# Dense feed-forward of layer 0: the hidden activations are produced already transposed, without the PE transposes through PSUM bank 6

A Trainium2 kernel in raw Bass, reviewed for correctness before it was run.

## The reference

~~~python
import jax, jax.numpy as jnp
from jax import lax
import numpy as np
D_MODEL = 1024
BATCH = 1
SEQ = 256
DEPTH = 2
N_HEADS = 16
HEAD_DIM = D_MODEL // N_HEADS
N_MIXERS = 2
DILATED_GROUPS = ((128, 1), (512, 4), (2048, 16))
N_DIL_GROUPS = len(DILATED_GROUPS)
N_KV_HEADS = 4
Q_PER_KV = N_HEADS // N_KV_HEADS
Q_BLOCK = 128
GRID_W = 64
ROPE_THETA = 10000.0
D_FF = (7 * D_MODEL) // 2
N_EXPERTS = 8
TOP_K = 2
N_MOD = 6
EPS = 1e-6
NEG_INF = -1e30
kernel_name = 'hybrid_dilated_axial_moe_encoder'
def rms_norm(x, g):
    xf = x.astype(jnp.float32)
    y = xf * lax.rsqrt(jnp.mean(xf * xf, axis=-1, keepdims=True) + EPS)
    return (y * g.astype(jnp.float32)).astype(x.dtype)
def modulate(x, g, shift, scale):
    return rms_norm(x, g) * (1 + scale[:, None, :]) + shift[:, None, :]
def alibi_slopes(n):
    return jnp.exp2(-8.0 * jnp.arange(1, n + 1, dtype=jnp.float32) / n)
def dilated_window_attention(q, k, v, window, dilation, slopes):
    B, T, H, dh = q.shape
    n_side = window // (2 * dilation)
    blk = n_side
    L = T // dilation
    nb = -(-L // blk)
    Lp = nb * blk
    def split(a):
        a = a.reshape(B, L, dilation, H, dh).transpose(0, 2, 3, 1, 4)
        return jnp.pad(a, ((0, 0), (0, 0), (0, 0), (0, Lp - L), (0, 0)))
    def band(a):
        ap = jnp.pad(a, ((0, 0), (0, 0), (0, 0), (blk, blk), (0, 0)))
        ap = ap.reshape(B, dilation, H, nb + 2, blk, dh)
        return jnp.concatenate([ap[:, :, :, :-2], ap[:, :, :, 1:-1], ap[:, :, :, 2:]], axis=4)
    qb = split(q).reshape(B, dilation, H, nb, blk, dh)
    kb = band(split(k))
    vb = band(split(v))
    a = jnp.arange(blk)
    b = jnp.arange(3 * blk)
    i = jnp.arange(nb)
    rel = b[None, :] - blk - a[:, None]
    u_key = (i[:, None] - 1) * blk + b[None, :]
    valid = (jnp.abs(rel) <= n_side)[None] & ((u_key >= 0) & (u_key < L))[:, None, :]
    bias = -slopes[:, None, None] * (dilation * jnp.abs(rel)).astype(jnp.float32)
    s = jnp.einsum('brhnqd,brhnkd->brhnqk', qb, kb, preferred_element_type=jnp.float32) * (dh ** -0.5)
    s = jnp.where(valid, s + bias[:, None], NEG_INF)
    m = jnp.max(s, axis=-1, keepdims=True)
    p = jnp.exp(s - m)
    den = jnp.sum(p, axis=-1)
    o = jnp.einsum('brhnqk,brhnkd->brhnqd', p.astype(vb.dtype), vb,
                   preferred_element_type=jnp.float32) / den[..., None]
    lse = m[..., 0] + jnp.log(den)
    o = o.reshape(B, dilation, H, Lp, dh)[:, :, :, :L].transpose(0, 3, 1, 2, 4).reshape(B, T, H, dh)
    lse = lse.reshape(B, dilation, H, Lp)[:, :, :, :L].transpose(0, 3, 1, 2).reshape(B, T, H)
    return o, lse
def dilated_mixer(h, w_in, w_out):
    B, T, D = h.shape
    slopes = alibi_slopes(N_HEADS)
    outs, lses = [], []
    for g, (window, dilation) in enumerate(DILATED_GROUPS):
        qkv = (h @ w_in[:, g * 3 * D:(g + 1) * 3 * D]).reshape(B, T, 3, N_HEADS, HEAD_DIM)
        o, lse = dilated_window_attention(qkv[:, :, 0], qkv[:, :, 1], qkv[:, :, 2], window, dilation, slopes)
        outs.append(o)
        lses.append(lse)
    wts = jax.nn.softmax(jnp.stack(lses, axis=0), axis=0)
    o = jnp.sum(wts[..., None] * jnp.stack(outs, axis=0), axis=0)
    return o.reshape(B, T, D).astype(h.dtype) @ w_out
def rope_1d(x, pos):
    half = x.shape[-1] // 2
    freqs = ROPE_THETA ** (-jnp.arange(half, dtype=jnp.float32) / half)
    ang = pos[:, None] * freqs[None, :]
    cos = jnp.cos(ang)[None, :, None, :]
    sin = jnp.sin(ang)[None, :, None, :]
    x1, x2 = x[..., :half], x[..., half:]
    return jnp.concatenate([x1 * cos - x2 * sin, x1 * sin + x2 * cos], axis=-1)
def axial_rope(x):
    B, T, H, dh = x.shape
    rows = T // GRID_W
    row = jnp.broadcast_to(jnp.arange(rows, dtype=jnp.float32)[:, None], (rows, GRID_W)).reshape(T)
    col = jnp.broadcast_to(jnp.arange(GRID_W, dtype=jnp.float32)[None, :], (rows, GRID_W)).reshape(T)
    xf = x.astype(jnp.float32)
    r = dh // 2
    return jnp.concatenate([rope_1d(xf[..., :r], row), rope_1d(xf[..., r:], col)], axis=-1).astype(x.dtype)
def axial_gqa_mixer(h, w_in, q_norm_g, k_norm_g, w_out):
    B, T, D = h.shape
    kv_w = N_KV_HEADS * HEAD_DIM
    proj = h @ w_in
    q = proj[..., :D].reshape(B, T, N_HEADS, HEAD_DIM)
    k = proj[..., D:D + kv_w].reshape(B, T, N_KV_HEADS, HEAD_DIM)
    v = proj[..., D + kv_w:].reshape(B, T, N_KV_HEADS, HEAD_DIM)
    q = axial_rope(rms_norm(q, q_norm_g))
    k = axial_rope(rms_norm(k, k_norm_g))
    nq = T // Q_BLOCK
    qb = q.reshape(B, nq, Q_BLOCK, N_KV_HEADS, Q_PER_KV, HEAD_DIM).transpose(1, 0, 2, 3, 4, 5)
    scale = HEAD_DIM ** -0.5
    def attend(q_blk):
        s = jnp.einsum('bqkgd,bskd->bkgqs', q_blk, k, preferred_element_type=jnp.float32) * scale
        p = jax.nn.softmax(s, axis=-1)
        return jnp.einsum('bkgqs,bskd->bqkgd', p.astype(v.dtype), v)
    o = lax.map(attend, qb)
    o = o.transpose(1, 0, 2, 3, 4, 5).reshape(B, T, D)
    return o @ w_out
def swiglu(h, w_gate, w_up, w_down):
    return (jax.nn.silu(h @ w_gate) * (h @ w_up)) @ w_down
def moe_swiglu(h, router_w, w_gate, w_up, w_down):
    logits = (h @ router_w).astype(jnp.float32)
    top_val, top_idx = lax.top_k(logits, TOP_K)
    top_w = jax.nn.softmax(top_val, axis=-1)
    gates = jnp.sum(jax.nn.one_hot(top_idx, N_EXPERTS, dtype=jnp.float32) * top_w[..., None], axis=-2)
    gates = gates.astype(h.dtype)
    y = jnp.zeros_like(h)
    for e in range(N_EXPERTS):
        y = y + gates[..., e:e + 1] * swiglu(h, w_gate[e], w_up[e], w_down[e])
    return y
def setup_inputs(seed: int = 0) -> dict:
    key = jax.random.key(seed)
    ks = jax.random.split(key, 18)
    f32 = jnp.float32
    D = D_MODEL
    def nrm(k, shape, fan_in):
        return jax.random.normal(k, shape, f32) * (fan_in ** -0.5)
    return {
        'x': jax.random.normal(ks[0], (BATCH, SEQ, D), f32),
        'c': jax.random.normal(ks[1], (BATCH, D), f32),
        'mod_w': nrm(ks[2], (DEPTH, D, N_MOD * D), D),
        'mod_b': 0.02 * jax.random.normal(ks[3], (DEPTH, N_MOD * D), f32),
        'norm_g': 1.0 + 0.02 * jax.random.normal(ks[4], (DEPTH, 4, D), f32),
        'l0_w_in': nrm(ks[5], (D, N_DIL_GROUPS * 3 * D), D),
        'l0_w_out': nrm(ks[6], (D, D), D),
        'l0_ffn_w_gate': nrm(ks[7], (D, D_FF), D),
        'l0_ffn_w_up': nrm(ks[8], (D, D_FF), D),
        'l0_ffn_w_down': nrm(ks[9], (D_FF, D), D_FF),
        'l1_w_in': nrm(ks[10], (D, D + 2 * N_KV_HEADS * HEAD_DIM), D),
        'l1_q_norm_g': 1.0 + 0.02 * jax.random.normal(ks[11], (HEAD_DIM,), f32),
        'l1_k_norm_g': 1.0 + 0.02 * jax.random.normal(ks[12], (HEAD_DIM,), f32),
        'l1_w_out': nrm(ks[13], (D, D), D),
        'l1_router_w': nrm(ks[14], (D, N_EXPERTS), D),
        'l1_exp_w_gate': nrm(ks[15], (N_EXPERTS, D, D_FF), D),
        'l1_exp_w_up': nrm(ks[16], (N_EXPERTS, D, D_FF), D),
        'l1_exp_w_down': nrm(ks[17], (N_EXPERTS, D_FF, D), D_FF),
    }
def reference(x, c, mod_w, mod_b, norm_g, l0_w_in, l0_w_out, l0_ffn_w_gate, l0_ffn_w_up, l0_ffn_w_down,
              l1_w_in, l1_q_norm_g, l1_k_norm_g, l1_w_out, l1_router_w, l1_exp_w_gate, l1_exp_w_up,
              l1_exp_w_down):
    mixers = (
        lambda h: dilated_mixer(h, l0_w_in, l0_w_out),
        lambda h: axial_gqa_mixer(h, l1_w_in, l1_q_norm_g, l1_k_norm_g, l1_w_out),
    )
    channel_mixers = (
        lambda h: swiglu(h, l0_ffn_w_gate, l0_ffn_w_up, l0_ffn_w_down),
        lambda h: moe_swiglu(h, l1_router_w, l1_exp_w_gate, l1_exp_w_up, l1_exp_w_down),
    )
    c_act = jax.nn.silu(c)
    for i in range(DEPTH):
        mod = c_act @ mod_w[i] + mod_b[i]
        sh_a, sc_a, g_a, sh_f, sc_f, g_f = jnp.split(mod, N_MOD, axis=-1)
        y = mixers[i % N_MIXERS](modulate(x, norm_g[i, 0], sh_a, sc_a))
        x = x + g_a[:, None, :] * rms_norm(y, norm_g[i, 1])
        y = channel_mixers[i % 2](modulate(x, norm_g[i, 2], sh_f, sc_f))
        x = x + g_f[:, None, :] * rms_norm(y, norm_g[i, 3])
    return x
_drawn_inputs = setup_inputs
def setup_inputs(seed=0):
    import zlib
    import numpy as np
    out = dict(_drawn_inputs(seed))
    spreads = {}
    factors = {'l1_q_norm_g': 3.654, 'l1_k_norm_g': 3.653}
    for name, (base, spread) in spreads.items():
        noise = np.random.default_rng([zlib.crc32(name.encode()), seed]).standard_normal(out[name].shape)
        drawn = base * np.exp(spread * noise) if base else spread * noise
        out[name] = __import__('jax').numpy.asarray(drawn.astype(out[name].dtype))
    for name, factor in factors.items():
        out[name] = (out[name] * factor).astype(out[name].dtype)
    return out
~~~

## The kernel before

This version passed the check below.

Parts that the change does not touch are left out, as marked.

~~~python
from contextlib import ExitStack
import numpy as np
import concourse.bass as bass
from concourse import mybir
F32 = mybir.dt.float32
F32R = mybir.dt.float32r
BF16 = mybir.dt.bfloat16
I32 = mybir.dt.int32
ALU = mybir.AluOpType
ACT = mybir.ActivationFunctionType
AX = mybir.AxisListType.X
DGE_RING = 3072
VECTORS = 4 * 16
SETUP = 19 * 16
R_CHOSEN = 13
R_DIFF = 14
ROPE_TILE = 7
ROPE_END = 1 + 5 * ROPE_TILE
P = 128
D = 1024
T = 256
NT = T // P
KC = D // P
NH = 16
DH = D // NH
NKV = 4
NG = 3
DILATIONS = (1, 4, 16)
SIDE = 64
FF = 3584
NE = 8
NEXTRA = 3
NPASS = NE + NEXTRA
GRID_W = 64
EPS = 1e-6
BIG = 1e30
BANK = 512
RAW = 6
SPL = 3
MRAW = 4
TILE = 2048
M_QKV = 0
N_QKV_HALF = NG * 3 * 2
M_WO0 = M_QKV + 2 * N_QKV_HALF
M_FFN = M_WO0 + 4
NHALF = FF // 256
M_IN1 = M_FFN + 3 * NHALF
N_IN1 = 6
V_FFN = 6
M_WO1 = M_IN1 + N_IN1
M_MOE = M_WO1 + 4
NF = FF // 512
N_PASS = 6 * NF
SCATTER_BANKS = (2, 3, 7, 5)
C_ID, C_ONE, C_UP, C_IOTA, C_DESC, C_EI, C_COS, C_SIN, C_DIST = 0, 128, 256, 384, 512, 520, 528, 656, 784
SEEN = T + 2 * P
NCONST = C_DIST + NT * SEEN
# ... lines 58 to 88 left out
def build(nc, dram, out):
    ctx = ExitStack()
    with ctx:
        def sb(name, shape, dt=F32):
            return ctx.enter_context(nc.sbuf_tensor(name, shape, dt))
        def sem(name):
            return ctx.enter_context(nc.semaphore(name))
# ... lines 96 to 122 left out
        QT = arena[:, 0:3072].rearrange("p (g j t) -> p g j t", g=NG, j=4)
        KT = arena[:, 3072:6144].rearrange("p (g j t) -> p g j t", g=NG, j=4)
        V0 = arena[:, 6144:9216].rearrange("p (t g c) -> p t g c", t=NT, g=NG)
        SB = [b.rearrange("p (r k) -> p r k", r=2) for b in (arena[:, 9216:10240], arena[:, 10240:11264], gb[:, :])]
        PT = arena[:, 11264:13312].rearrange("p (b r k) -> p b r k", b=2, r=2)
# ... lines 128 to 157 left out
        R = {name: 16 * n for n, name in enumerate((
            "L", "eq", "cand", "oh1", "l2", "oh2", "mask", "gate", "rank", "tmp", "tmp2", "gt2", "pair"))}
        R_S = 16 * len(R)
        R_M1, R_F, R_M2, R_D, R_E, R_G1, R_G2, R_F2 = (R_S + 2 * n for n in range(8))
        R_OVF = R_S + 16
        R_CUM = R_S + 24
# ... lines 164 to 167 left out
        ps = ctx.enter_context(nc.psum_tensor("ps", [P, 8 * BANK], F32))
# ... lines 169 to 254 left out
        def _(sp):
            def fetch(s, rr, src, dims):
                waits(sp, lo_done, s - RAW + 1 + 6 * rr)
                k, n = dims
                sp.dma_start(raw[s % RAW][:, :].rearrange("p (k n) -> p k n", k=k), src).then_inc(landed[s % RAW], 16)
            def columns(w, c0, n=256):
                return w[:, bass.ds(c0, n)].rearrange("(k p) c -> p k c", p=P)
# ... lines 262 to 333 left out
        def _(pool):
            def fetch_vector(layer, v):
                for kc in range(KC):
                    waits(pool, mod_used, 48 * layer + 8 * v + kc - MRAW + 1)
                    src = dram["mod_w"][layer, kc * P:(kc + 1) * P, bass.ds(v * D, D)]
                    pool.dma_start(mraw[kc % MRAW][:, :], src).then_inc(mod_landed[kc % MRAW], 16)
            fetch_vector(0, 0)
            with pool.Fori(1, 6) as v:
# ... lines 342 to 345 left out
        def _(act):
            def high(s, rr=0):
                act.wait_ge(landed[s % RAW], 16 * (s // RAW + 1) + 16 * rr)
                waits(act, w_used, s - SPL + 1 + 6 * rr)
                act.activation(whi[s % SPL][:, :], raw[s % RAW][:, :], ACT.Copy).then_inc(hi_done, 1)
            def squares(c, srcs, wait_for=None):
                act.activation(warm[:, :], ones[:, 0:1], ACT.Sqrt)
# ... lines 353 to 358 left out
                act.activation(rstd[:, c, :], rms[:, c, :], ACT.Sqrt).then_inc(sqrt_done, 1)
            def modulated(k, split=True):
                act.wait_ge(acol_done, k + 1)
                for q in range(2):
# ... lines 363 to 368 left out
                if split:
                    for q in range(4):
# ... lines 371 to 374 left out
                        act.activation(ahi[:, 2 * q:2 * q + 2, :], ht[:, 2 * q:2 * q + 2, :],
                                       ACT.Copy).then_inc(ahi_done, 1)
            def gate_row(k):
                act.wait_ge(gbp_done, k + 1)
                act.activation(gb[:, :], ps[:, 4 * BANK:6 * BANK], ACT.Copy).then_inc(gb_done, 1)
            act.dma_start(rows[0:64, 0, :], dram["norm_g"].rearrange("l n (k p) -> (l n k) p", p=P)).then_inc(vectors, 16)
            act.dma_start(rows[64:72, 0, :], dram["c"].rearrange("b (k p) -> (b k) p", p=P)).then_inc(vectors, 16)
# ... lines 382 to 394 left out
            with act.Fori(0, 2) as half:
                for k in range(N_QKV_HALF):
                    g, n, c = k // 6, k // 2 % 3, k % 2
                    act.wait_ge(w_used, k + 1 + N_QKV_HALF * half)
                    src = bank(k % 2)
                    if n == 0:
                        ins = act.activation(QT[:, g, 2 * c:2 * c + 2, :], src, ACT.Copy, scale=float(DH) ** -0.5)
                    elif n == 1:
                        ins = act.activation(KT[:, g, 2 * c:2 * c + 2, :], src, ACT.Copy)
                    else:
                        ins = act.activation(V0[:, :, g, c * 256:c * 256 + 256], src.rearrange("p (t c) -> p t c", t=NT),
                                             ACT.Copy)
                    ins.then_inc(qkv_evac, 1)
                    high(k + SPL, 3 * half)
                for t in range(12):
# ... lines 410 to 416 left out
                    if 2 <= t <= 9:
                        u = t - 2
                        act.wait_ge(pt_done, 8 * half + u + 1)
                        act.activation(PT[:, u % 2, :, :].rearrange("p r k -> p (r k)"), ps[:, 4 * BANK:6 * BANK],
                                       ACT.Copy).then_inc(pte_a, 1)
                    if t >= 5 and t % 2:
                        jp = (t - 5) // 2
                        act.wait_ge(pv_done, 8 * half + 2 * jp + 2)
                        act.activation(oT[:, bass.ds(half * 4 + jp, 1), :].rearrange("p a t -> p (a t)"),
                                       bank(6 + jp % 2, 0, T), ACT.Copy).then_inc(o_done, 1)
            def mixer_out(at, m, sub, pairs):
                for q in range(4):
                    act.wait_ge(o_done, pairs - 6 + 2 * q)
                    act.activation(ahi[:, 2 * q:2 * q + 2, :], oT[:, 2 * q:2 * q + 2, :],
                                   ACT.Copy).then_inc(ahi_done, 1)
                for j in range(3):
                    high(m + j + SPL)
                gate_row(sub)
                squares_out(1 + 4 * (sub // 2), sub, m + 4)
                high(m + 3 + SPL)
            def squares_out(c, sub, used):
                squares(c, [ps[:, 2 * tt * BANK:2 * (tt + 1) * BANK] for tt in range(NT)],
                        [(first_out, sub + 1), (w_used, used)])
            def before_channel(sub):
                squares(2 + 2 * sub, [xs[:, tt, :] for tt in range(NT)], [(x_new, 2 * sub + tt + 1) for tt in range(NT)])
            mixer_out(1, M_WO0, 0, 8)
            before_channel(0)
            modulated(1)
            def silu(f, used):
                act.wait_ge(w_used, used)
                waits(act, h_ready, f)
                act.activation(sgl, bank(4), ACT.Silu).then_inc(silu_done, 1)
            def hidden_high(f):
                act.wait_ge(t_done, f + 1)
                act.activation(hhi[:, :], bank(6), ACT.Copy).then_inc(hhi_done, 1)
            def dense_step(f, s, rr):
                silu(f, s + 1 + 6 * rr)
                high(s + SPL, rr)
                hidden_high(f - 1)
                high(s + 1 + SPL, rr)
                high(s + 2 + SPL, rr)
            silu(0, M_FFN + 1)
            high(M_FFN + SPL)
            high(M_FFN + 1 + SPL)
            with act.Fori(0, (NHALF - 2) // 4) as i:
                for k in range(4):
                    dense_step(4 * i + k + 1, M_FFN + 2 + 3 * k, 2 * i)
            dense_step(NHALF - 1, M_FFN + 3 * NHALF - 4, 0)
            hidden_high(NHALF - 1)
            gate_row(1)
            squares_out(3, 1, M_IN1)
            high(M_IN1 - 1 + SPL)
            before_channel(1)
            modulated(2)
            for k in range(N_IN1):
                act.wait_ge(w_used, M_IN1 + k + 1)
                if k < 5:
                    if k:
                        act.wait_ge(rope, 2 + (k - 1) * ROPE_TILE)
                    act.activation(t2[:, 0].rearrange("p t h d -> p (t h d)"), bank(k % 2), ACT.Square)
                act.activation(qkv[:, :, k * 256:k * 256 + 256], bank(k % 2).rearrange("p (t c) -> p t c", t=NT),
                               ACT.Copy).then_inc(in1_evac, 1)
                high(M_IN1 + k + SPL)
                if k < 5:
                    act.wait_ge(rope, 3 + k * ROPE_TILE)
                    act.activation(hs1[:, 0, k], hs1[:, 1, k], ACT.Sqrt).then_inc(hroot, 1)
            for q in range(6):
                act.wait_ge(pt_done, 16 + q + 1)
                src = bank(4 + q % 2)
                if q < 4:
                    ins = act.activation(QT1[:, 2 * q:2 * q + 2, :], src, ACT.Copy, scale=float(DH) ** -0.5)
                else:
                    ins = act.activation(KT1[:, 2 * q - 8:2 * q - 6, :], src, ACT.Copy)
                ins.then_inc(q1_evac, 1)
            for t in range(20):
# ... lines 492 to 499 left out
                if t >= 5 and t % 2:
                    i = (t - 5) // 2
                    act.wait_ge(pv_done, 16 + 2 * i + 2)
                    act.activation(oT[:, i, :], bank(6 + i % 2, 0, T), ACT.Copy).then_inc(o_done, 1)
            mixer_out(4, M_WO1, 2, 16)
            before_channel(2)
            modulated(3, split=False)
            act.wait_ge(route, R_DIFF)
            act.activation(rt[:, R_E:R_E + 2], rt[:, R_D:R_D + 2], ACT.Exp).then_inc(e_gate, 1)
# ... lines 509 to 515 left out
            def gathered_high(p):
                act.wait_ge(xg_done, p + 1)
                act.activation(ahi[:, :, 0:P], xg, ACT.Copy).then_inc(ahi_done, 1)
            def expert_step(f, s, rr, first):
                high(s + SPL, rr)
                silu(f, s + 2 + 6 * rr)
                high(s + 1 + SPL, rr)
                if not first:
                    hidden_high(f - 1)
                for j in range(2, 4 if first else 6):
                    high(s + j + SPL, rr)
            gathered(0)
# ... lines 528 to 530 left out
            with act.Fori(0, npass) as p:
                expert_step(NHALF + NF * p, M_MOE, NF * p, True)
                gathered(p + 1)
                with act.Fori(1, NF) as i:
                    expert_step(NHALF + NF * p + i, M_MOE + 4, NF * p + i - 1, False)
                hidden_high(NHALF + NF * p + NF - 1)
                act.wait_ge(w_used, M_MOE + N_PASS * p + N_PASS - 4)
                gathered_high(p + 1)
                for j in range(2):
                    high(M_MOE + N_PASS - 2 + j + SPL, NF * p)
                act.wait_ge(w_used, M_MOE + N_PASS * (p + 1))
                act.activation(ye, ps[:, 0:2 * BANK], ACT.Copy).then_inc(ye_done, 1)
            gate_row(3)
            act.wait_ge(y_add, 5 + 4 * npass)
            squares(7, [yacc[:, tt, :] for tt in range(NT)])
        @block.tensor
        def _(pe):
# ... lines 548 to 555 left out
            def weights(s, a, z):
                return whi[s % SPL][:, a:z], wlo[s % SPL][:, a:z]
            def tokens_by_columns(b, s, rr=0, stage=None):
                ready(s, rr)
                for tt in range(NT):
                    for kc in range(KC):
                        if stage is not None and tt == 0 and kc % 2 == 0:
                            pe.wait_ge(alo_done, 4 * stage + kc // 2 + 1)
                        ins = products(bank(b, tt * 256, tt * 256 + 256), act_T(kc, tt * P, tt * P + P),
                                       weights(s, kc * 256, kc * 256 + 256), kc == 0, kc == KC - 1)
                ins.then_inc(w_used, 1)
            def columns_by_tokens(b, s, rr=0, stage=None):
                ready(s, rr)
                for c in range(2):
                    for kc in range(KC):
                        if stage is not None and c == 0 and kc % 2 == 0:
                            pe.wait_ge(alo_done, 4 * stage + kc // 2 + 1)
                        ins = products(bank(b, c * T, c * T + T), weights(s, kc * 256 + c * P, kc * 256 + c * P + P),
                                       act_T(kc, 0, T), kc == 0, kc == KC - 1)
                ins.then_inc(w_used, 1)
            def transpose_stream(k, src_ready, after=None):
                src_ready()
# ... lines 578 to 601 left out
            pe.transpose(bank(4, 0, 72), rows[0:72, 0, :], ident[0:72, 0:72])
            pe.transpose(bank(4, 128, 224), rows[0:96, 1, :], ident[0:96, 0:96]).then_inc(turned, 1)
            column_sums(0)
            column_sums(1)
            transpose_stream(0, lambda: (pe.wait_ge(xn_done, 2), pe.wait_ge(cols, 1)))
            with pe.Fori(0, 2) as half:
                for k in range(N_QKV_HALF):
# ... lines 609 to 612 left out
                    else:
                        tokens_by_columns(k % 2, M_QKV + k, 3 * half)
                    if k == 9:
                        column_sums(2 * half + 2)
                def scores(v):
# ... lines 618 to 623 left out
                    for g, keys, at in ((0, slice(0, T), 0), (1, own, T), (2, own, T + P)):
                        for r in range(2):
                            h = slice(64 * r, 64 * r + 64)
                            ins = pe.matmul(bank(2 * (v % 2) + r, at, at + keys.stop - keys.start),
                                            QT[h, g, jp, own], KT[h, g, jp, keys], start=True, stop=True)
                    ins.then_inc(s_done, 1)
                scores(0)
                for t in range(11):
                    if 2 <= t <= 9:
# ... lines 633 to 636 left out
                        for r in range(2):
                            for c in range(4):
                                ins = pe.transpose(bank(4 + r, c * P, c * P + P), SB[u % 3][:, r, c * P:c * P + P], ident)
                        ins.then_inc(pt_done, 1)
                    if t < 7:
# ... lines 642 to 659 left out
            def mixer_out(k, m, sub):
                for j in range(4):
                    pe.wait_ge(alo_done, 4 * k + j + 1)
                    ready(m + j)
                    if j == 3:
                        spread_gate(sub)
                    for tt in range(NT):
                        for n in range(2):
                            for kk in range(2):
                                kc = 2 * j + kk
                                ins = products(bank(2 * tt + n), act_T(kc, tt * P, tt * P + P),
                                               weights(m + j, kk * D + n * BANK, kk * D + n * BANK + BANK),
                                               kc == 0, kc == KC - 1)
                        if j == 3 and tt == 0:
                            ins.then_inc(first_out, 1)
                    ins.then_inc(w_used, 1)
            mixer_out(1, M_WO0, 0)
            transpose_stream(1, lambda: pe.wait_ge(xn_done, 4))
            def open_banks(n):
                for b in range(n):
                    pe.matmul(bank(b), zb[:, 0:P], zb[:, :], start=True, stop=False, skip_group_check=True)
            def hidden_T(f, dense):
                pe.wait_ge(h_ready, f + 1)
                for fc in range(4):
                    at = (fc % 2 * 256 + fc // 2 * P) if dense else fc * P
                    ins = pe.transpose(bank(6, fc * P, fc * P + P), hsb[:, at:at + P], ident)
                ins.then_inc(t_done, 1)
            def down_tile(f, s, rr, fc0, dense, last=False):
                if fc0 == 0:
                    pe.wait_ge(hlo_done, f + 1)
                ready(s, rr)
                for tt in range(NT if dense else 1):
                    for n in range(2):
                        for k in range(2):
                            fc = (2 * k + tt) if dense else fc0 + k
                            ins = products(bank(2 * tt + n), (hhi[:, fc * P:fc * P + P], hlo[:, fc * P:fc * P + P]),
                                           weights(s, k * D + n * BANK, k * D + n * BANK + BANK), False, last and k == 1)
                    if dense and last and tt == 0:
                        ins.then_inc(first_out, 1)
                ins.then_inc(w_used, 1)
            def dense_step(f, s, rr, V=None):
                pe.wait_ge(silu_done, f)
                tokens_by_columns(4, s, rr)
                hidden_T(f - 1, True)
                tokens_by_columns(5, s + 1, rr)
                down_tile(f - 1, s + 2, rr, 0, True)
                if V is not None:
                    column_sums(V)
            pe.wait_ge(zeroed, 1)
            pe.wait_ge(x_new, 2)
            open_banks(4)
            pe.wait_ge(htv_done, 4)
            tokens_by_columns(4, M_FFN, 0, 2)
            tokens_by_columns(5, M_FFN + 1)
            with pe.Fori(0, (NHALF - 2) // 4) as i:
                for k in range(4):
                    dense_step(4 * i + k + 1, M_FFN + 2 + 3 * k, 2 * i, V_FFN + 2 * i + k // 2 if k % 2 else None)
            dense_step(NHALF - 1, M_FFN + 3 * NHALF - 4, 0)
            hidden_T(NHALF - 1, True)
            spread_gate(1)
            down_tile(NHALF - 1, M_IN1 - 1, 0, 0, True, last=True)
            transpose_stream(2, lambda: pe.wait_ge(xn_done, 6))
            for k in range(N_IN1):
                if k >= 2:
                    pe.wait_ge(in1_evac, k - 1)
                tokens_by_columns(k % 2, M_IN1 + k, 0, 3 if k == 0 else None)
            pe.wait_ge(rope, ROPE_END)
            for q in range(6):
                if q >= 2:
                    pe.wait_ge(q1_evac, q - 1)
                for j in range(2):
                    i = 2 * q + j
                    for tt in range(NT):
                        ins = pe.transpose(bank(4 + q % 2, (2 * j + tt) * P, (2 * j + tt + 1) * P),
                                           t1[:, tt, i * P:i * P + P], ident)
                ins.then_inc(pt_done, 1)
            def scores(u):
                i, tt = u // 2, u % 2
                if u == 0:
                    pe.wait_ge(q1_evac, 6)
                if u >= 2:
                    pe.wait_ge(e_done, 16 + u - 1)
                for r in range(2):
                    ins = pe.matmul(bank(2 * (u % 2) + r, 0, T), QT1[64 * r:64 * r + 64, i, tt * P:tt * P + P],
                                    KT1[64 * r:64 * r + 64, i // 2, :], start=True, stop=True)
                ins.then_inc(s_done, 1)
            scores(0)
            for t in range(19):
                if 2 <= t <= 17:
# ... lines 749 to 752 left out
                    for c in range(4):
                        ins = pe.transpose(bank(4 + u % 2, c * P, c * P + P), P1[:, u % 3, c * P:c * P + P], ident)
                    ins.then_inc(pt_done, 1)
                if t < 15:
# ... lines 757 to 784 left out
            for at, first, second in ((0, ones, ones), (NE, upper, None), (2 * NE, ones, upper)):
                pe.matmul(bank(5, at, at + NE), first, mask[0], start=True, stop=second is None)
                if second is not None:
                    ins = pe.matmul(bank(5, at, at + NE), second, mask[1], start=False, stop=True)
            ins.then_inc(counted, 1)
            def gather(p):
# ... lines 791 to 797 left out
            def expert_tiles(b, s, rr):
                for k in range(2):
                    ready(s + k, rr)
                    for kk in range(4):
                        kc = 4 * k + kk
                        ins = products(bank(b), act_T(kc, 0, P), weights(s + k, kk * BANK, kk * BANK + BANK),
                                       kc == 0, kc == KC - 1)
                    ins.then_inc(w_used, 1)
            def scatter(p):
                pe.wait_ge(ye_done, p + 1)
                pe.wait_ge(selT_e, p + 1)
                for n in range(4):
                    pe.matmul(bank(SCATTER_BANKS[n]), SgT[:, n // 2 * P:n // 2 * P + P],
                              ye[:, n % 2 * BANK:n % 2 * BANK + BANK], start=True, stop=True).then_inc(scat, 1)
            gather(0)
            pe.wait_ge(routed, 1)
            npass = pe.value_load(ids[0:1, NPASS + 1:NPASS + 2], min_val=NE, max_val=NPASS)
            with pe.Fori(0, npass) as p:
                rr = NF * p
                f = NHALF + NF * p
                pe.wait_ge(alo_done, 20 + p + 1)
                pe.wait_ge(silu_done, f)
                pe.wait_ge(selT_e, p + 1)
                expert_tiles(4, M_MOE, rr)
                pe.wait_ge(h_ready, f)
                pe.wait_ge(y_add, 4 * p + 1)
                expert_tiles(5, M_MOE + 2, rr)
                gather(p + 1)
                pe.wait_ge(ye_done, p + 1)
                open_banks(2)
                with pe.Fori(1, NF) as i:
                    pe.wait_ge(silu_done, f + i)
                    expert_tiles(4, M_MOE + 4, rr + i - 1)
                    hidden_T(f + i - 1, False)
                    expert_tiles(5, M_MOE + 6, rr + i - 1)
                    down_tile(f + i - 1, M_MOE + 8, rr + i - 1, 0, False)
                    down_tile(f + i - 1, M_MOE + 9, rr + i - 1, 2, False)
                hidden_T(f + NF - 1, False)
                scatter(p)
                pe.wait_ge(sg_done, p + 1)
                for tt in range(NT):
                    ins = pe.transpose(bank(4, tt * P, tt * P + P), Sg[:, tt, :], ident)
                ins.then_inc(selT, 1)
                down_tile(f + NF - 1, M_MOE + N_PASS - 2, rr, 0, False)
                down_tile(f + NF - 1, M_MOE + N_PASS - 1, rr, 2, False, last=True)
            pe.wait_ge(y_add, 4 * npass + 1)
            pe.wait_ge(selT_e, npass + 1)
            spread_gate(3)
            pe.wait_ge(gb_done, 4)
            scatter(npass)
        @block.vector
        def _(dve):
            def low(s, rr=0):
                dve.wait_ge(hi_done, s + 1 + 6 * rr)
                waits(dve, w_used, s - SPL + 1 + 6 * rr)
                dve.tensor_tensor(wlo[s % SPL][:, :], raw[s % RAW][:, :], whi[s % SPL][:, :].bitcast(F32),
                                  ALU.subtract).then_inc(lo_done, 1)
            def mod_tile(V, kc):
                dve.wait_ge(mod_landed[kc % MRAW], 16 * (2 * V + kc // MRAW + 1))
                src, c = mraw[kc % MRAW][:, :], ccol[:, kc:kc + 1]
                if kc == 0:
                    waits(dve, colsum, V)
                    dve.tensor_scalar(acc[:, :], src, c, None, ALU.mult).then_inc(mod_used, 1)
                else:
                    dve.wait_ge(mod_used, 8 * V + kc)
                    dve.scalar_tensor_tensor(acc[:, :], src, c, acc[:, :], ALU.mult, ALU.add).then_inc(mod_used, 1)
            def mod_store(V, b=7):
                dve.wait_ge(colsum, V + 1)
# ... lines 866 to 891 left out
            def low_stationary(k):
                for q in range(4):
                    dve.wait_ge(ahi_done, 4 * k + q + 1)
                    dve.tensor_tensor(alo[:, 2 * q:2 * q + 2, :], ht[:, 2 * q:2 * q + 2, :],
                                      ahi[:, 2 * q:2 * q + 2, :].bitcast(F32), ALU.subtract).then_inc(alo_done, 1)
            def diagonals(sub):
                dve.wait_ge(mcol_done, sub // 2 * 6 + sub % 2 * 3 + 3)
                dve.tensor_tensor(gcol[:, sub, :], gate_of(sub), norm_of(sub, 1), ALU.mult).then_inc(gcol_done, 1)
                dve.wait_ge(gcol_done, sub + 1)
                for kc in range(KC):
                    ins = dve.tensor_scalar(dg[:, kc * P:(kc + 1) * P], ident, gcol[:, sub, kc:kc + 1], None, ALU.mult)
                ins.then_inc(dg_done, 1)
            def residual(c, sub, ys):
# ... lines 905 to 931 left out
            with dve.Fori(0, 2) as half:
# ... lines 933 to 944 left out
                for t in range(9):
                    if t < 8:
# ... lines 947 to 954 left out
                        dve.wait_ge(sb_done, 16 * half + 2 * u + 2)
                        dve.tensor_reduce(nm[:, 2 * u:2 * u + 2], SB[u % 3], AX, ALU.max, negate=True).then_inc(nm_done, 1)
                    if t == 1:
                        mod_store(2 * half + 3)
# ... lines 959 to 967 left out
            def mixer_out(k, m, c, sub):
                for q in range(4):
                    dve.wait_ge(ahi_done, 4 * k + q + 1)
                    dve.tensor_tensor(alo[:, 2 * q:2 * q + 2, :], oT[:, 2 * q:2 * q + 2, :],
                                      ahi[:, 2 * q:2 * q + 2, :].bitcast(F32), ALU.subtract).then_inc(alo_done, 1)
                diagonals(sub)
                for j in range(3):
                    low(m + j + SPL)
                residual(c, sub, y_banks)
            mixer_out(1, M_WO0, 1, 0)
            modulation(1)
            dve.wait_ge(x_new, 2)
            normalise(2, 1)
            low(M_WO0 + 3 + SPL)
            modulated(1)
            low_stationary(2)
            diagonals(1)
            def hidden(f, used):
                dve.wait_ge(silu_done, f + 1)
                dve.wait_ge(w_used, used)
                dve.tensor_tensor(hsb, sgl, bank(5), ALU.mult).then_inc(h_ready, 1)
            def hidden_low(f):
                dve.wait_ge(hhi_done, f + 1)
                dve.tensor_tensor(hlo[:, :], bank(6), hhi[:, :].bitcast(F32), ALU.subtract).then_inc(hlo_done, 1)
            def dense_step(f, s, rr, V=None, between=()):
                low(s + SPL, rr)
                hidden_low(f - 1)
                for k in between[0:1]:
                    mod_tile(V, k)
                hidden(f, s + 2 + 6 * rr)
                low(s + 1 + SPL, rr)
                for k in between[1:3]:
                    mod_tile(V, k)
                low(s + 2 + SPL, rr)
                for k in between[3:]:
                    mod_tile(V, k)
            low(M_FFN + SPL)
            hidden(0, M_FFN + 2)
            low(M_FFN + 1 + SPL)
            with dve.Fori(0, (NHALF - 2) // 4) as i:
                for k in range(4):
                    V = V_FFN + 2 * i + k // 2
                    dense_step(4 * i + k + 1, M_FFN + 2 + 3 * k, 2 * i, V, range(5, KC) if k % 2 else range(5))
                    if k % 2:
                        mod_store(V)
            dense_step(NHALF - 1, M_FFN + 3 * NHALF - 4, 0)
            hidden_low(NHALF - 1)
            residual(3, 1, y_banks)
            modulation(2)
            dve.wait_ge(x_new, 4)
            normalise(4, 2)
            low(M_IN1 - 1 + SPL)
            modulated(2)
            low_stationary(3)
            step = [0]
            def chain(ins):
                step[0] += 1
                ins.then_inc(rope, 1)
                dve.wait_ge(rope, step[0])
            for tt in range(NT):
                for n in range(2):
                    g = gq[:, n, :].rearrange("p (b c d) -> p b c d", b=2, c=2)
                    sn = cst[:, C_SIN + tt * DH:C_SIN + tt * DH + DH].rearrange("p (b c d) -> p b c d", b=2, c=2)
                    so = sg_[:, tt, n, :].rearrange("p (b c d) -> p b c d", b=2, c=2)
                    dve.tensor_tensor(cg[:, tt, n, :], gq[:, n, :], cst[:, C_COS + tt * DH:C_COS + tt * DH + DH], ALU.mult)
                    for c in range(2):
                        ins = dve.tensor_tensor(so[:, :, c, :], g[:, :, 1 - c, :], sn[:, :, c, :], ALU.mult)
            chain(ins)
            for k in range(N_IN1):
                if k < 5:
# ... lines 1038 to 1041 left out
                    chain(dve.tensor_scalar(hs1[:, 1, k], hs1[:, 2, k], 1.0 / DH, EPS, ALU.mult, ALU.add))
                low(M_IN1 + k + SPL)
                if k < 5:
                    dve.wait_ge(hroot, k + 1)
# ... lines 1046 to 1055 left out
                    if n == 0:
                        dst = t1[:, :, k * 256:k * 256 + 256].rearrange("p t (h d) -> p t h d", d=DH)
                        chain(dve.tensor_tensor(dst, qk, t2[:, 1], ALU.add))
                    else:
                        dst = t1[:, :, D:D + 2 * NKV * DH].rearrange("p t (h c d) -> p t h c d", h=NKV, c=2)
                        for c in range(2):
# ... lines 1062 to 1064 left out
            for t in range(19):
                if t < 16:
                    u = t
                    dve.wait_ge(s_done, 16 + u + 1)
                    src = ps[:, 2 * (u % 2) * BANK:2 * (u % 2) * BANK + 2 * BANK].rearrange("p (r c) -> p r c", r=2)
                    dve.tensor_reduce(nm[:, 2 * u:2 * u + 2], src[:, :, 0:T], AX, ALU.max, negate=True).then_inc(nm_done, 1)
                if 1 <= t <= 16:
                    u = t - 1
# ... lines 1073 to 1140 left out
            for d in (1, 2, 4):
                routing(dve.tensor_copy(b, a))
                routing(dve.tensor_tensor(b[:, d:NE], a[:, d:NE], a[:, 0:NE - d], ALU.add))
                a, b = b, (other if b is cum else cum)
            total = a[:, NE - 1:NE]
            routing(dve.tensor_scalar(idf[:, NPASS + 1:NPASS + 2], total, float(NE), None, ALU.add))
            routing(dve.tensor_tensor(b, a, ovf, ALU.subtract))
            before = b
            routing(dve.memset(tab[:, :, :], -1.0))
# ... lines 1150 to 1154 left out
            for x in range(NEXTRA):
# ... lines 1156 to 1158 left out
                for name, at in (("rank", 0), ("gate", 2)):
                    routing(dve.tensor_tensor(r3("tmp"), r3(name), over_tiles(sel), ALU.mult))
                    if at:
                        routing(dve.tensor_reduce(tab[:, NE + x, at:at + 2], r3("tmp"), AX, ALU.add))
                    else:
                        routing(dve.tensor_reduce(per_tile(R_F), r3("tmp"), AX, ALU.add))
                        routing(dve.tensor_scalar(tab[:, NE + x, 0:2], per_tile(R_F), -float(P), None, ALU.add))
# ... lines 1166 to 1174 left out
            def gathered_low(p):
                dve.wait_ge(ahi_done, 20 + p + 1)
                dve.tensor_tensor(alo[:, :, 0:P], xg, ahi[:, :, 0:P].bitcast(F32), ALU.subtract).then_inc(alo_done, 1)
            gathered_low(0)
            dve.memset(yacc, 0.0).then_inc(y_add, 1)
            diagonals(3)
            with dve.Fori(0, npass) as p:
                rr = NF * p
                f = NHALF + NF * p
                dve.tensor_copy(cur[:, :], tab[:, bass.ds(p, 2), :].rearrange("p a c -> p (a c)")).then_inc(cur_done, 1)
                dve.wait_ge(cur_done, p + 1)
                for tt in range(NT):
                    ins = dve.tensor_scalar(Sg[:, tt, :], iota, cur[:, tt:tt + 1], cur[:, 2 + tt:3 + tt],
                                            ALU.is_equal, ALU.mult)
                ins.then_inc(sg_done, 1)
                slots([cur[:, 4 + tt:5 + tt] for tt in range(NT)])
                for k in range(3):
                    low(M_MOE + k + SPL, rr)
                hidden(f, M_MOE + 4 + 6 * rr)
                low(M_MOE + 3 + SPL, rr)
                with dve.Fori(1, NF) as i:
                    s, q = M_MOE + 4, rr + i - 1
                    low(s + SPL, q)
                    low(s + 1 + SPL, q)
                    hidden_low(f + i - 1)
                    low(s + 2 + SPL, q)
                    hidden(f + i, s + 4 + 6 * q)
                    for k in range(3, 6):
                        low(s + k + SPL, q)
                hidden_low(f + NF - 1)
                dve.wait_ge(selT, p + 1)
                dve.tensor_copy(SgT, bank(4, 0, NT * P)).then_inc(selT_e, 1)
                gathered_low(p + 1)
                add_scattered(p)
                for k in range(2):
                    low(M_MOE + N_PASS - 2 + k + SPL, rr)
            add_scattered(npass)
            residual(7, 3, [yacc[:, tt, :] for tt in range(NT)])
_INS = ["x", "c", "mod_w", "mod_b", "norm_g", "l0_w_in", "l0_w_out", "l0_ffn_w_gate", "l0_ffn_w_up", "l0_ffn_w_down",
        "l1_w_in", "l1_q_norm_g", "l1_k_norm_g", "l1_w_out", "l1_router_w", "l1_exp_w_gate", "l1_exp_w_up",
        "l1_exp_w_down"]
def kernel(**inputs):
    import concourse.bacc as bacc
    from concourse.bass_utils import run_bass_kernel_spmd
    nc = bacc.Bacc("TRN2", target_bir_lowering=False, num_devices=1, dynamic_dma_scratch_size=DGE_RING)
    arrays = {name: np.ascontiguousarray(inputs[name]) for name in _INS}
    arrays["consts"] = constants()
    dram = {name: nc.dram_tensor(name, a.shape, mybir.dt.from_np(a.dtype), kind="ExternalInput").ap()
            for name, a in arrays.items()}
    out = nc.dram_tensor("out", (1, T, D), F32, kind="ExternalOutput").ap()
    build(nc, dram, out)
# ... lines 1226 to 1228 left out
~~~

## The change

The gate and up projections of the dense FFN now run through `columns_by_tokens`, so the hidden block leaves PSUM with hidden columns on partitions and tokens along the free axis, which is the layout the down projection needs as its stationary operand. The four PE transposes per step and the round trip through bank 6 disappear from the dense part. ScalarE rounds `hsb` directly into `hhi`, and VectorE subtracts to get `hlo`. The expert part keeps its transposes, with the `t_done` count rebased to start there, and the modulation tiles on VectorE are redistributed 6 and 2 over each pair of steps.

~~~diff
--- before.py
+++ after.py
@@ -446,14 +446,18 @@
                 act.wait_ge(w_used, used)
                 waits(act, h_ready, f)
                 act.activation(sgl, bank(4), ACT.Silu).then_inc(silu_done, 1)
             def hidden_high(f):
-                act.wait_ge(t_done, f + 1)
+                act.wait_ge(t_done, f + 1 - NHALF)
                 act.activation(hhi[:, :], bank(6), ACT.Copy).then_inc(hhi_done, 1)
+            def dense_high(f, used):
+                act.wait_ge(h_ready, f + 1)
+                act.wait_ge(w_used, used)
+                act.activation(hhi[:, :], hsb, ACT.Copy).then_inc(hhi_done, 1)
             def dense_step(f, s, rr):
+                dense_high(f - 1, s + 6 * rr)
                 silu(f, s + 1 + 6 * rr)
                 high(s + SPL, rr)
-                hidden_high(f - 1)
                 high(s + 1 + SPL, rr)
                 high(s + 2 + SPL, rr)
             silu(0, M_FFN + 1)
             high(M_FFN + SPL)
@@ -461,9 +465,9 @@
             with act.Fori(0, (NHALF - 2) // 4) as i:
                 for k in range(4):
                     dense_step(4 * i + k + 1, M_FFN + 2 + 3 * k, 2 * i)
             dense_step(NHALF - 1, M_FFN + 3 * NHALF - 4, 0)
-            hidden_high(NHALF - 1)
+            dense_high(NHALF - 1, M_IN1 - 1)
             gate_row(1)
             squares_out(3, 1, M_IN1)
             high(M_IN1 - 1 + SPL)
             before_channel(1)
@@ -677,13 +681,12 @@
             transpose_stream(1, lambda: pe.wait_ge(xn_done, 4))
             def open_banks(n):
                 for b in range(n):
                     pe.matmul(bank(b), zb[:, 0:P], zb[:, :], start=True, stop=False, skip_group_check=True)
-            def hidden_T(f, dense):
+            def hidden_T(f):
                 pe.wait_ge(h_ready, f + 1)
                 for fc in range(4):
-                    at = (fc % 2 * 256 + fc // 2 * P) if dense else fc * P
-                    ins = pe.transpose(bank(6, fc * P, fc * P + P), hsb[:, at:at + P], ident)
+                    ins = pe.transpose(bank(6, fc * P, fc * P + P), hsb[:, fc * P:fc * P + P], ident)
                 ins.then_inc(t_done, 1)
             def down_tile(f, s, rr, fc0, dense, last=False):
                 if fc0 == 0:
                     pe.wait_ge(hlo_done, f + 1)
@@ -698,25 +701,25 @@
                         ins.then_inc(first_out, 1)
                 ins.then_inc(w_used, 1)
             def dense_step(f, s, rr, V=None):
                 pe.wait_ge(silu_done, f)
-                tokens_by_columns(4, s, rr)
-                hidden_T(f - 1, True)
-                tokens_by_columns(5, s + 1, rr)
+                columns_by_tokens(4, s, rr)
+                pe.wait_ge(h_ready, f)
+                columns_by_tokens(5, s + 1, rr)
                 down_tile(f - 1, s + 2, rr, 0, True)
                 if V is not None:
                     column_sums(V)
             pe.wait_ge(zeroed, 1)
             pe.wait_ge(x_new, 2)
             open_banks(4)
             pe.wait_ge(htv_done, 4)
-            tokens_by_columns(4, M_FFN, 0, 2)
-            tokens_by_columns(5, M_FFN + 1)
+            columns_by_tokens(4, M_FFN, 0, 2)
+            columns_by_tokens(5, M_FFN + 1)
             with pe.Fori(0, (NHALF - 2) // 4) as i:
                 for k in range(4):
                     dense_step(4 * i + k + 1, M_FFN + 2 + 3 * k, 2 * i, V_FFN + 2 * i + k // 2 if k % 2 else None)
             dense_step(NHALF - 1, M_FFN + 3 * NHALF - 4, 0)
-            hidden_T(NHALF - 1, True)
+            pe.wait_ge(h_ready, NHALF)
             spread_gate(1)
             down_tile(NHALF - 1, M_IN1 - 1, 0, 0, True, last=True)
             transpose_stream(2, lambda: pe.wait_ge(xn_done, 6))
             for k in range(N_IN1):
@@ -827,13 +830,13 @@
                 open_banks(2)
                 with pe.Fori(1, NF) as i:
                     pe.wait_ge(silu_done, f + i)
                     expert_tiles(4, M_MOE + 4, rr + i - 1)
-                    hidden_T(f + i - 1, False)
+                    hidden_T(f + i - 1)
                     expert_tiles(5, M_MOE + 6, rr + i - 1)
                     down_tile(f + i - 1, M_MOE + 8, rr + i - 1, 0, False)
                     down_tile(f + i - 1, M_MOE + 9, rr + i - 1, 2, False)
-                hidden_T(f + NF - 1, False)
+                hidden_T(f + NF - 1)
                 scatter(p)
                 pe.wait_ge(sg_done, p + 1)
                 for tt in range(NT):
                     ins = pe.transpose(bank(4, tt * P, tt * P + P), Sg[:, tt, :], ident)
@@ -985,34 +988,34 @@
             def hidden(f, used):
                 dve.wait_ge(silu_done, f + 1)
                 dve.wait_ge(w_used, used)
                 dve.tensor_tensor(hsb, sgl, bank(5), ALU.mult).then_inc(h_ready, 1)
-            def hidden_low(f):
+            def hidden_low(f, src):
                 dve.wait_ge(hhi_done, f + 1)
-                dve.tensor_tensor(hlo[:, :], bank(6), hhi[:, :].bitcast(F32), ALU.subtract).then_inc(hlo_done, 1)
+                dve.tensor_tensor(hlo[:, :], src, hhi[:, :].bitcast(F32), ALU.subtract).then_inc(hlo_done, 1)
             def dense_step(f, s, rr, V=None, between=()):
                 low(s + SPL, rr)
-                hidden_low(f - 1)
-                for k in between[0:1]:
+                hidden_low(f - 1, hsb)
+                for k in between[0:2]:
                     mod_tile(V, k)
                 hidden(f, s + 2 + 6 * rr)
                 low(s + 1 + SPL, rr)
-                for k in between[1:3]:
+                for k in between[2:4]:
                     mod_tile(V, k)
                 low(s + 2 + SPL, rr)
-                for k in between[3:]:
+                for k in between[4:]:
                     mod_tile(V, k)
             low(M_FFN + SPL)
             hidden(0, M_FFN + 2)
             low(M_FFN + 1 + SPL)
             with dve.Fori(0, (NHALF - 2) // 4) as i:
                 for k in range(4):
                     V = V_FFN + 2 * i + k // 2
-                    dense_step(4 * i + k + 1, M_FFN + 2 + 3 * k, 2 * i, V, range(5, KC) if k % 2 else range(5))
+                    dense_step(4 * i + k + 1, M_FFN + 2 + 3 * k, 2 * i, V, range(6, KC) if k % 2 else range(6))
                     if k % 2:
                         mod_store(V)
             dense_step(NHALF - 1, M_FFN + 3 * NHALF - 4, 0)
-            hidden_low(NHALF - 1)
+            hidden_low(NHALF - 1, hsb)
             residual(3, 1, y_banks)
             modulation(2)
             dve.wait_ge(x_new, 4)
             normalise(4, 2)
@@ -1195,14 +1198,14 @@
                 with dve.Fori(1, NF) as i:
                     s, q = M_MOE + 4, rr + i - 1
                     low(s + SPL, q)
                     low(s + 1 + SPL, q)
-                    hidden_low(f + i - 1)
+                    hidden_low(f + i - 1, bank(6))
                     low(s + 2 + SPL, q)
                     hidden(f + i, s + 4 + 6 * q)
                     for k in range(3, 6):
                         low(s + k + SPL, q)
-                hidden_low(f + NF - 1)
+                hidden_low(f + NF - 1, bank(6))
                 dve.wait_ge(selT, p + 1)
                 dve.tensor_copy(SgT, bank(4, 0, NT * P)).then_inc(selT_e, 1)
                 gathered_low(p + 1)
                 add_scattered(p)
~~~

## The check

The check is the build for the chip, then a run in the instruction-level simulator with its race detector on. The run must end, and the outputs must be finite and agree with the reference within bounds. The ways it can end:

A. it passes
B. a data race: two accesses to the same memory (SBUF, PSUM or DRAM) that nothing orders, a PSUM bank conflict among them
C. a semaphore race: a wait that different increments can meet, or an increment or clear that is not ordered with a wait and can change what the wait sees
D. deadlock or hang: instructions wait on each other for ever, whether the build finds the cycle, the simulator stops, or the run times out
E. NaN or inf turns up in an output or on the way
F. wrong values: finite, but they differ from the reference by more than the check allows
G. a read of memory that was never written or still holds another tile's data, or an access out of bounds
H. the build refuses the kernel: no space, an operand or instruction that the hardware rules do not allow, or a check of the builder such as low-precision accumulation
I. the chip stops the program with an error

## The review, before the run

**Layout.** `columns_by_tokens` puts hidden chunk `c` at `bank(b, c * T, c * T + T)`, so `hsb` column `c*256 + token` holds hidden column `c*128 + p`. For chunk k and token tile tt the offset is `k*256 + tt*128`, which is `(2k+tt)*128`. `down_tile` reads `fc = (2 * k + tt)` at `fc * P`, so they agree. The weight rows `k * D + ...` belong to the same chunk k. The alo waits of stage 2 cover all kc during c = 0. Each accumulation group in the bank closes before the next opens.

**`hhi`.** ACT rewrites it in `dense_high(f - 1, s + 6 * rr)`. Tiles run gate0, up0, then gate f, up f, down f-1. Tile s is gate f, so tile s-1 is down f-2, the last PE reader of the old `hhi`, and `w_used >= s` means it has finished.
- At f=1, s = M_FFN+2, and the wait only needs up0.
- At f=2, s = M_FFN+5, and down(0) is tile M_FFN+4.
- Each loop trip adds 12 tiles, matching 6*rr with rr = 2i.
- The last step has f=13, s = M_FFN+38. The tail call uses M_IN1-1 = M_FFN+41, so it waits for down(12) at tile M_FFN+40.

The old VectorE read of `hhi` is covered because down f-2 waited for `hlo_done`.

**`hlo`.** `hidden_low` waits `hhi_done`, which now follows that same `w_used` wait. PE is therefore done with the old `hlo`, as `t_done` ensured before.

**`hsb`.** DVE writes it and ACT reads it after `h_ready >= f+1`. DVE reads it after `hhi_done`, which follows `h_ready`, so the same-engine read after write goes through semaphores. The next `hidden` comes after `hidden_low` has waited for ACT's copy.

What remains is VectorE's own read in `hidden_low(f - 1, hsb)` followed by its write in `hidden(f)`. With two mod tiles between them, the second waits `mod_used` of the first. In the final dense step there are none, and only in-order execution orders the pair. This is a write after a read on one in-order engine. The Trainium skill's page "VectorE: DVE Perf Modes" reports stale data for the opposite order, read after write. This place deserves the least trust.

After the dense part, later users of aliased memory follow down(13), which needs `hlo_done` 14.

**Banks 4 and 5.** Gate f waits `silu_done >= f`. Up f waits the new `pe.wait_ge(h_ready, f)`, which replaces the wait inside `hidden_T`. `spread_gate(1)` is preceded by `h_ready >= NHALF`, and hidden(13) itself waited for silu(13), so both banks are free. Bank 6 simply loses its dense use.

**`t_done`.** It now increments only for experts. The first expert call has f = NHALF and waits 14 + 1 - 14 = 1. Each pass makes NF transposes and NF `hidden_high` calls, so the counts stay matched. An omitted line using `t_done` would matter, but the shown users are all converted.

**Deadlock.** ACT's `dense_high(f-1)` needs hidden(f-1) and down(f-2). Both depend only on ACT and DVE work issued in step f-1 or earlier. PE's down(f-1) needs `hidden_low(f-1)`, which precedes `hidden(f)` on DVE and does not wait for up f. `mod_tile(V, 0)` waits for column sums that PE issues after down(f-2), already supplied.

**Mod tiles.** Even steps run 0..5 as 2+2+2 and odd steps run 6 and 7. That is eight per V, in order, before `mod_store(V)`.

**Operands and numerics.** `hsb`, `hhi` and `hlo` are all 512 wide, and `hsb` is fully written first. The hi/lo split is unchanged, since the removed transpose only moved data.

Chances: A 79%, B 8%, C 2%, D 4%, E 1%, F 3%, G 1%, H 1%, I 1%.

Forecast: A

## The result

The version failed with a data race.

~~~text
RaceCondition: Single-core race (core 0)
WRITE(arena) without proper synchronization with prior op READ(arena) which is DVE instruction #371, but this WRITE is only synchronized with DVE instructions through #367.
Prior Instruction I-5712 : DVE TensorTensor wait:S[hhi_done]>=13 out=[dt.float32r@hlo_set:[[512, 128], [1, 512]]] in=[dt.float32@arena_set+3584:[[13312, 128], [1, 512]], dt.float32@hhi_set:[[512, 128], [1, 512]]] op=AluOpType.subtract  update:S[hlo_done]++1
Current Instruction I-5715 : DVE TensorTensor wait:S[w_used]>=80 out=[dt.float32@arena_set+3584:[[13312, 128], [1, 512]]] in=[dt.float32@arena_set+3072:[[13312, 128], [1, 512]], dt.float32@ps_set+2560:[[4096, 128], [1, 512]]] op=AluOpType.mult  update:S[h_ready]++1
~~~

## The repair

A later version passed the same check. Against the failing version:

~~~diff
--- before.py
+++ after.py
@@ -991,18 +991,19 @@
                 dve.tensor_tensor(hsb, sgl, bank(5), ALU.mult).then_inc(h_ready, 1)
             def hidden_low(f, src):
                 dve.wait_ge(hhi_done, f + 1)
                 dve.tensor_tensor(hlo[:, :], src, hhi[:, :].bitcast(F32), ALU.subtract).then_inc(hlo_done, 1)
             def dense_step(f, s, rr, V=None, between=()):
                 low(s + SPL, rr)
                 hidden_low(f - 1, hsb)
                 for k in between[0:2]:
                     mod_tile(V, k)
+                dve.wait_ge(hlo_done, f)
                 hidden(f, s + 2 + 6 * rr)
                 low(s + 1 + SPL, rr)
                 for k in between[2:4]:
                     mod_tile(V, k)
                 low(s + 2 + SPL, rr)
                 for k in between[4:]:
                     mod_tile(V, k)
             low(M_FFN + SPL)
             hidden(0, M_FFN + 2)
~~~

## Why

**The fault.** The change makes VectorE a reader of `hsb`. `hidden_low(f - 1, hsb)` now reads the buffer that `hidden(f, s + 2 + 6 * rr)` overwrites a few instructions later on the same engine. Before the change `hidden_low` read `bank(6)`. The dense reader of `hsb` was then PE's `hidden_T(f - 1, True)`. PE issued it before the up tile of step f, so `dve.wait_ge(w_used, used)` in `hidden` covered it.

**Which step the tool names.**
- `NHALF` is 3584 // 256 = 14, so the closing `dense_step(NHALF - 1, M_FFN + 3 * NHALF - 4, 0)` is f = 13.
- `hidden_low(12, hsb)` waits `hhi_done` at 13, which is the prior instruction.
- `N_QKV_HALF` is 18, `M_WO0` is 36 and `M_FFN` is 40, so s is 78. `hidden(13, 80)` then waits `w_used` at 80, which is the current instruction. The last loop step, f = 12, waits 77.
- The shared range is `arena_set+3584`. The other inputs of the write are `arena_set+3072` and `ps_set+2560`, and 2560 is 5 × 512, bank 5. That is the `hidden` line with `sgl` and `bank(5)`.

**Why neither wait orders the pair.**
- `silu_done >= 14` comes from ACT, whose silu(13) follows `dense_high(12)`. It says nothing of VectorE's later read.
- `w_used >= 80` means tiles through 79, the up tile of step 13, are done. The first PE tile that depends on `hidden_low(12)` is down(12), tile 80, through `pe.wait_ge(hlo_done, f + 1)`. Its increment makes `w_used` 81.

VectorE therefore holds no wait that implies its instruction #371 has finished, and the tool says it is synchronised only through #367. The detector did not take program order on VectorE as ordering for this pair.

**Why the loop steps were not reported.** The 12 loop steps put two modulation tiles between the read and the write. The second waits `dve.wait_ge(mod_used, 8 * V + kc)`, an increment made by the first, which comes after the read. Steps with even `k` have tiles 0 and 1 there, those with odd `k` have 6 and 7. The final step has `between=()`, so nothing stands between.

**The repair.** It is one line, `dve.wait_ge(hlo_done, f)` before `hidden`. `hidden_low(f - 1)` makes increment number f of `hlo_done`, so in the final step the wait is for 13, exactly the read in question. VectorE then writes `hsb` only after that read has completed. This is real ordering and does not merely hide the report. It cannot block for ever, because `hidden_low(f - 1)` is ahead in the same queue. In the 12 loop steps it repeats what the modulation tiles already gave. The repair has no other lines, and the later version passed.

**Not settled.** The output of the failing version was not compared, since the race stopped the run. A wait placed only in the closing step would by the same count suffice; that is not run.

## On a chip

Harm on a chip is not shown: the pair is a write after a read of the same addresses in the same order on one in-order queue. The Trainium skill's page "VectorE: DVE Perf Modes" measures stale data for a read after a write with no semaphore between two VectorE instructions, and says an instruction that is not held can start before the pipe has emptied, but it gives no measurement for this order. Only the checker's objection is established here.

## The review in hindsight

The review found the exact pair and step: "In the final dense step there are none, and only in-order execution orders the pair." It gave that place the least trust, then forecast A with 8% on B. So it named the cause and chose the wrong letter.

The step that went wrong is "This is a write after a read on one in-order engine." It was taken as enough because the skill page's measurement concerns read after write. The check, however, includes a race detector, and the question was whether that detector credits program order within an engine. The review pointed to nothing that supported that assumption for VectorE. The kernel makes VectorE wait on its own semaphores in several places: `dve.wait_ge(mod_used, 8 * V + kc)`, `dve.wait_ge(gcol_done, sub + 1)` and the `chain` helper. Those showed that queue order alone was not being relied on there.

The review closed the loop steps by a semaphore and the last step by queue order alone. That difference between two calls of one helper was the evidence that one call lacked what the other had.

## What to carry to other kernels

When a change moves a read of a buffer onto the engine that later overwrites it, look for a semaphore wait between that read and the write, because this race detector did not accept VectorE's program order for such a pair. A wait on another engine's counter helps only if its increment depends on the read having finished, so count which tile or step that value stands for. Check the peeled first and last calls of a helper separately: ordering that comes from optional work between two instructions disappears where that work is empty.
